# A change to a kernel

A Trainium2 kernel in raw Bass. Each change is traced through the code before it is run; then its result is given, and at the end why.

## The inputs

From the reference program:

~~~python
D_MODEL = 1024
BATCH = 1
SEQ = 512
DEPTH = 2
HEAD_DIM = 64
N_HEADS_A = D_MODEL // HEAD_DIM
WIDTH_A = N_HEADS_A * HEAD_DIM
N_Q_HEADS_B = D_MODEL // HEAD_DIM
N_KV_HEADS_B = 4
GROUP_B = N_Q_HEADS_B // N_KV_HEADS_B
WIDTH_B = N_Q_HEADS_B * HEAD_DIM
KV_WIDTH_B = N_KV_HEADS_B * HEAD_DIM
WINDOW = 128
Q_BLOCK = 128
ROT_DIM = HEAD_DIM // 4
ROPE_THETA = 500000.0
EPS = 1e-6
N_A_LAYERS = DEPTH // 2
N_B_LAYERS = DEPTH - N_A_LAYERS
DEPTH_2 = 1
D_MIX = D_MODEL
HG_HEADS = 4
HG_DK = 128
HG_DV = 128
HG_WIDTH = HG_HEADS * HG_DV
HG_CHUNK = 64
SA_HEADS = 4
SA_HEAD_DIM = 64
SA_WIDTH = SA_HEADS * SA_HEAD_DIM
IDX_HEADS = 8
IDX_DIM = 32
IDX_TOPK_MAX = 256
IDX_TOPK_DIV = 4
CV_WIDTH = D_MIX - HG_WIDTH - SA_WIDTH
CV_WIDTH_FILTER = 31
D_FF = 4 * D_MODEL
N_MOD = 6
NEG_BIG = -1e30
TINY = 1e-30
D_IN = sum(IN_SIZES)
_drawn_inputs = setup_inputs
def setup_inputs(seed=0):
    out = dict(first_inputs(seed))
    for name, value in second_inputs(seed + 1).items():
        if name != "x":
            out[name + "_2"] = value
    return out
def setup_inputs(seed=0):
    import zlib
    import numpy as np
    out = dict(_drawn_inputs(seed))
    spreads = {}
    factors = {'norm_a_g': 7.429,
     'b_forget': 4.405,
     'qnorm_a_g': 8.0,
     'knorm_a_g': 8.0,
     'kv_norm_g': 8.0,
     'knorm_b_g': 8.0,
     'norm_b_g': 8.0,
     'qnorm_b_g': 8.0,
     'sinks': 64.0,
     'norm_mix_w_2': 31.368,
     'hg_onorm_w_2': 64.0,
     'cv_b_2': 200.0,
     'cv_ln_w_2': 200.0,
     'cv_ln_b_2': 200.0,
     'ada_b_2': 7.212,
     'norm_mlp_w_2': 8.0,
     'cv_w_2': 12.502,
     'mlp_w1_2': 7.846,
     'mlp_w2_2': 7.245}
    for name, (base, spread) in spreads.items():
        noise = np.random.default_rng([zlib.crc32(name.encode()), seed]).standard_normal(out[name].shape)
        drawn = base * np.exp(spread * noise) if base else spread * noise
        out[name] = __import__('jax').numpy.asarray(drawn.astype(out[name].dtype))
    for name, factor in factors.items():
        out[name] = (out[name] * factor).astype(out[name].dtype)
    return out
~~~

## The kernel

This version passes the check below. Parts that the changes do not touch are left out, as marked.

~~~python
import math
import numpy as np
import concourse.bass as bass
from concourse import mybir
from contextlib import ExitStack
D = 1024
SEQ = 512
P = 128
KT = D // P
NQ = SEQ // P
DH = 64
WIDTH_A = 1024
EPS = 1e-6
SLOTS = 4
AHEAD = 3
# ... lines 16 to 21 left out
VEC = {}
# ... lines 23 to 30 left out
TURN_PARTS = [6.28125, _second, TWO_PI - 6.28125 - _second]
PI_DOWN = 3.1415925
# ... lines 33 to 42 stand in the diff
        self.slot = (base + j) % SLOTS
        self.of_slot = i * (per // SLOTS) + (base + j) // SLOTS
        self.of_pair = i * (per // 2) + (base + j) // 2
        self.bank = (base + j) % 2
        self.of_bank = i * (per // 2) + (base + j) // 2
# ... lines 48 to 55 left out
def wait(eng, sem, value):
    if not isinstance(value, int) or value > 0:
        eng.wait_ge(sem, value)
# ... lines 59 to 75 left out
        self.eng, self.sem, self.base, self.here, self.i, self.per = eng, sem, 0, 0, 0, 0
# ... lines 77 to 81 left out
def repeated(eng, turns, body, link=None, first=0):
# ... lines 83 to 101 left out
def build(nc, a, out):
# ... lines 103 to 106 left out
    with ctx:
        def sb(name, shape, dt=f32):
            return ctx.enter_context(nc.sbuf_tensor(name, shape, dt))
        sems = {}
        def sem(name):
            counter, base = AFTER.get(name, (name, 0))
            if counter not in sems:
                sems[counter] = ctx.enter_context(nc.semaphore(counter))
            return sems[counter]
        def since(name):
            return AFTER.get(name, (name, 0))[1]
# ... lines 118 to 125 left out
        ident = sb("ident", [P, P])
# ... lines 127 to 139 left out
        cs = sb("cs", [P, 2, SEQ])
        cosb, sinb = cs[:, 0, :], cs[:, 1, :]
        scr = sb("scr", [P, 4096])
# ... lines 143 to 148 left out
        tmp = sb("tmp", [P, 2, SEQ])
        qraw, kraw, vraw = sb("qraw", [P, SEQ]), sb("kraw", [P, SEQ]), sb("vraw", [P, SEQ])
        zraw, th = sb("zraw", [P, SEQ]), sb("th", [P, SEQ])
# ... lines 152 to 155 left out
        og = sb("og", [P, SEQ])
# ... lines 157 to 177 left out
        LOW, ASUM, ASHARE, AFREE = range(4)
        sa = sb("sa", [P, 2, 4, 2, NQ])
        TOP, NEGM, SUM, SINKE, TOTAL, SHARE = range(6)
        bs = sb("bs", [P, 2, 6, 2, NQ])
        MEAN, SQUARE, ROOT, MINUS = range(4)
# ... lines 183 to 185 left out
        sqT, skT, svT = cbias, kd[:, 0:2, :], [vraw[:, :], zraw[:, :]]
        svp = vb[:, :, :, :].rearrange("p a b c -> p (a b c)").rearrange("p (q d) -> p q d", q=NQ)
        ca, cb, cth2 = [rms[:, 1, :], rinv[:, 1, :]], tmp, sq
        TAPS = 30
        cx = scr[:, 3072:4096].rearrange("p (c s) -> p c s", c=2)
# ... lines 191 to 200 stand in the diff
        state = scr[:, 1024:1408].rearrange("p (c k) -> p c k", c=3)
# ... lines 202 to 206 left out
        S = [ctx.enter_context(nc.psum_tensor(f"S{n}", [P, SEQ], f32)) for n in range(2)]
        T = [ctx.enter_context(nc.psum_tensor(f"T{n}", [P, SEQ], f32)) for n in range(2)]
        O = ctx.enter_context(nc.psum_tensor("O", [P, SEQ], f32))
        N = ctx.enter_context(nc.psum_tensor("N", [P, SEQ], f32))
        w_here = [sem(f"w_here{n}") for n in range(2)]
        w_hi, w_lo, gemm_done = sem("w_hi"), sem("w_lo"), sem("gemm_done")
        UA, UOA, UKV, UB, UOB, UI, UH, UOM, UM = 1, 33, 41, 45, 61, 69, 82, 98, 106
# ... lines 214 to 216 left out
        A_ROUND = [[(3, 0, 4 * P)], [(2, 0, 3 * P)], [(1, 0, 2 * P), (0, 2 * P, P)]]
        A_BLOCKS = [[(3, 0), (3, 1), (3, 2), (3, 3)], [(2, 0), (2, 1), (2, 2)], [(1, 0), (1, 1), (0, 0)]]
# ... lines 219 to 228 left out
        KE, QE, LV0 = 0, 1, 2
# ... lines 230 to 264 left out
            sp.wait_ge(sem("a_o"), 24)
# ... lines 266 to 311 left out
        def _(pool):
            g = nc.gpsimd
            link = Link(pool, sem("pool_link"))
            def split_lo(u):
                pool.wait_ge(w_hi, u.n + 1)
                wait(pool, gemm_done, u.n - (SLOTS - 1))
                g.tensor_tensor(wL[:, u.slot], w32[:, u.slot % 2], wH[:, u.slot].bitcast(f32),
                                ALU.subtract).then_inc(w_lo, 1)
            def split_next(u):
                if u.n + AHEAD < NU:
                    split_lo(Unit(u.n + AHEAD))
# ... lines 323 to 336 left out
            for n in range(2):
                pool.wait_ge(sem("cg_softplus"), n + 1)
                link(g.tensor_scalar(cx[:, n, :], cb[:, n, :], 0.0, None, ALU.min))
                g.tensor_tensor(cth2[:, n, :], cx[:, n, :], cth2[:, n, :], ALU.subtract).then_inc(sem("cg_logsig"), 1)
            pool.wait_ge(sem("cg_sigmoid"), 2)
            for k in range(2):
                g.tensor_tensor(cx[:, k, :], ca[k], cth2[:, k, :], ALU.mult).then_inc(sem("conv_in"), 1)
            def add_terms(first, last_):
                for n in range(first, last_):
                    pool.wait_ge(sem("conv_term"), n + 3)
                    wait(pool, sem("conv_added"), n - 1)
# ... lines 348 to 369 stand in the diff
                split_lo(Unit(UH + AHEAD, j))
            for n in range(8):
                split_next(Unit(UOM, n))
# ... lines 373 to 377 left out
        mm = nc.tensor.matmul
        v, s = nc.vector, nc.scalar
        def rsqrt_scalar(link, which, scale, taken, done, mean=None):
            mean = rms[:, which, :] if mean is None else mean
            link(s.activation(rinv[:, which, :], N[:, :], ACT.Ln, bias=epsc[:, 0:1], scale=scale))
            s.activation(mean, N[:, :], ACT.Identity, bias=epsc[:, 0:1], scale=scale).then_inc(taken, 1)
            link(s.activation(rinv[:, which, :], rinv[:, which, :], ACT.Exp, scale=-0.5))
            s.activation(sq[:, which, :], rinv[:, which, :], ACT.Square).then_inc(done, 1)
        def rsqrt_vector(link, which, mean=None, root=None):
# ... lines 387 to 395 left out
        def square(act, key, k, x_ready, before=0):
# ... lines 397 to 402 left out
        def norm_high(act, key, tiles=range(KT)):
            _, _, shift, H, L = NORMS[key]
            for k in tiles:
                act.wait_ge(sem(f"h32_{key}"), k + 1 + since(f"h32_{key}"))
                bias = 0.0 if shift is None else modT[:, shift + k:shift + k + 1]
# ... lines 408 to 458 left out
        FIRST, SECOND = range(KT // 2), range(KT // 2, KT)
        def silu_scalar_1(act, link, ph, n, z, th):
            link(s.activation(th, z, ACT.Abs))
            link(s.activation(th, th, ACT.Exp, scale=-1.0))
            s.activation(th, th, ACT.Ln, bias=1.0).then_inc(sem(f"{ph}_softplus"), 1)
# ... lines 464 to 467 left out
        def silu_scalar_2(act, ph, n, th):
            act.wait_ge(sem(f"{ph}_logsig"), n + 1 + since(f"{ph}_logsig"))
            s.activation(th, th, ACT.Exp).then_inc(sem(f"{ph}_sigmoid"), 1)
# ... lines 471 to 533 left out
            wait(pe, sem("a_logits"), 8 * n + 2 * r)
# ... lines 535 to 541 left out
                last.then_inc(sem("a_scores"), 1)
# ... lines 543 to 547 left out
                dve.wait_ge(sem("a_scores"), 2 * turn + h + 1)
                wait(dve, sem("a_pT"), 2 * turn - 3 + h)
# ... lines 550 to 553 left out
                                           accum_out=sa[:, n % 2, LOW, h, q:q + 1]).then_inc(sem("a_logits"), 1)
# ... lines 555 to 561 left out
                    act.wait_ge(sem("a_logits"), done)
                    part = slot[:, h * 512 + at:h * 512 + at + w]
                    s.activation(part, part, ACT.Exp, bias=sa[:, n % 2, LOW, h, q:q + 1], scale=-1.0,
                                 accum_out=sa[:, n % 2, ASUM, h, q:q + 1]).then_inc(sem("a_exps"), 1)
# ... lines 566 to 569 left out
                pe.wait_ge(sem("a_exps"), 8 * n + 2 * r + (h + 1) * len(A_ROUND[r]))
                wait(pe, sem("a_pT_out"), 2 * turn + h - 1)
# ... lines 572 to 576 left out
                last.then_inc(sem("a_pT"), 1)
        def take_turned_a(act, n, r):
            turn = 3 * n + r
            slot = ringT[:, turn % 2 * 1024:turn % 2 * 1024 + 1024]
            w = len(A_BLOCKS[r]) * P
            for h in range(2):
                act.wait_ge(sem("a_pT"), 2 * turn + h + 1)
                wait(act, sem("a_o"), turn - 1)
                s.activation(slot[:, h * 512:h * 512 + w], T[h][:, 0:w], ACT.Copy).then_inc(sem("a_pT_out"), 1)
        def mix_a(pe, n, r):
            turn = 3 * n + r
            slot = ringT[:, turn % 2 * 1024:turn % 2 * 1024 + 1024]
            if r == 0:
                wait(pe, sem("a_gated"), n)
            pe.wait_ge(sem("a_pT_out"), 2 * turn + 2)
# ... lines 592 to 595 left out
            last.then_inc(sem("a_o"), 1)
        def shares_a(dve, n):
            dve.wait_ge(sem("a_exps"), 8 * n + 8)
            v.reciprocal(sa[:, n % 2, ASHARE], sa[:, n % 2, ASUM]).then_inc(sem("a_share"), 1)
        wide_a = tmp[:, 0, :]
        def widen_a(act, n):
            act.wait_ge(sem("a_share"), n + 1)
            wait(act, sem("a_spread"), n)
            s.activation(wide_a.rearrange("p (q h d) -> p q h d", q=NQ, h=2),
                         sa[:, n % 2, ASHARE].rearrange("p h q -> p q h").unsqueeze(3).broadcast_to((P, NQ, 2, DH)), ACT.Copy
                         ).then_inc(sem("a_wide"), 1)
        def spread_a(pe, n):
            pe.wait_ge(sem("a_wide"), n + 1)
# ... lines 609 to 611 left out
            last.then_inc(sem("a_spread"), 1)
        def gate_a(dve, link, n):
            dve.wait_ge(sem("a_silu"), n + 1)
            wait(dve, sem("a_gated_lo"), n)
            dve.wait_ge(sem("a_o"), 3 * n + 3)
            link(v.tensor_tensor(og[:, :], O[:, :], sg[:, :], ALU.mult))
            dve.wait_ge(sem("a_spread"), n + 1)
            v.tensor_tensor(og[:, :], og[:, :], N[:, :], ALU.mult).then_inc(sem("a_gated"), 1)
        def take_v(act, m):
            u = unit_a(m, 2)
# ... lines 622 to 710 stand in the diff
        def low_c(dve, t):
            dve.wait_ge(sem("a_gated_hi"), 9 + t)
            v.tensor_tensor(lo1[:, 4 + t, :], og[:, :], hi1[:, 4 + t, :].bitcast(f32), ALU.subtract).then_inc(sem("a_gated_lo"), 1)
        def take_az(act, link, n):
# ... lines 715 to 717 left out
            s.activation(zraw[:, :], G[u.bank][:, :], ACT.Copy).then_inc(sem("a_zraw"), 1)
# ... lines 719 to 752 left out
        def exps_b(act, n, r):
            st = bs[:, n % 2]
            act.wait_ge(sem("b_negmax"), 2 * n + r + 1)
            for h in range(2):
                wait(act, sem("b_pT"), 4 * n + 2 * r + h - 1)
                for q, at, w in B_ROUND[r]:
                    s.activation(pb[:, h * 512 + at:h * 512 + at + w], S[h][:, at:at + w], ACT.Exp,
                                 bias=st[:, NEGM, h, q:q + 1], scale=bq[:, n % 2, ROOT, h, q:q + 1],
# ... lines 761 to 876 left out
        def _(pe):
# ... lines 878 to 886 left out
                wait(pe, sem("a_pT_out"), 6 * m - 1)
# ... lines 888 to 1033 left out
            def index_scores(first, last_):
                for n in range(first, last_):
                    q, lo = 1 + n // 8, 32 * (n % 4)
                    wait(pe, sem("i_acc"), n - 3)
                    mm(index_bank(n)[:, 0:(q + 1) * P], iqT[lo:lo + 32, n % 8 // 4, q * P:(q + 1) * P],
                       ik4[lo:lo + 32, 0:(q + 1) * P], start=True, stop=True, tile_position=(lo, 0)).then_inc(sem("i_scores"), 1)
            def gemm_i(n, part=range(KT)):
                gemm(pe, Unit(UI, n), hi2, lo2, mark("i_raw", n - 1), part=part)
            gemm_i(3)
            pe.wait_ge(sem("i_raw"), 3)
            for q in range(NQ):
                last = nc.tensor.transpose(T[0][:, q * P:(q + 1) * P], vraw[:, q * P:(q + 1) * P], ident[:, :])
# ... lines 1046 to 1060 stand in the diff
                for q in range(NQ):
                    last = nc.tensor.transpose(T[n][:, q * P:(q + 1) * P], svT[n][:, q * P:(q + 1) * P], ident[:, :])
# ... lines 1063 to 1069 stand in the diff
                last.then_inc(sem("h_gturn"), 1)
# ... lines 1071 to 1076 stand in the diff
                    pe.wait_ge(sem("h_a0"), t + 1 + since("h_a0"))
                elif j > 4 or t:
                    pe.wait_ge(sem("h_aT"), (7 * t + j - 2 if j > 4 else 7 * t - 1 + j) + since("h_aT"))
                for c in range(3 if j == KE else 4):
                    last = mm(S[j % 2][:, c * P:(c + 1) * P], gT[:, c * P:(c + 1) * P], steps[j], start=True, stop=True)
# ... lines 1082 to 1088 stand in the diff
                for c in range(NQ):
                    if p == 2:
                        last = mm(out_[0:64, c, :], x[:, c * P:c * P + 64], x[:, c * P + 64:(c + 1) * P], start=True, stop=True)
                        continue
                    for b in range(2):
                        at = slice(c * P + 64 * b, c * P + 64 * b + 64)
                        last = mm(out_[64 * b:64 * b + 64, c, :], hk[:, at] if p < 2 else x[:, at],
                                  hq[:, at] if p == 1 else x[:, at], start=True, stop=True)
                last.then_inc(sem("h_products"), 1)
# ... lines 1098 to 1103 stand in the diff
            def turn_h(t):
                pe.wait_ge(sem("h_raw2"), t + 1 + since("h_raw2"))
# ... lines 1106 to 1147 left out
            def gemm_h(t, j, part=range(KT)):
                free = [mark("h_raw2", t) if t else mark("i_raw", 12), mark("h_raw3", t) if t else mark("i_raw", 13),
                        mark("h_klog", t + 1), mark("h_raw1", t + 1)][j]
                gemm(pe, Unit(UH + 4 * t + j), hi2, lo2, free, part=part)
# ... lines 1152 to 1156 left out
            def fill(t, k):
# ... lines 1158 to 1164 left out
                else:
                    if k % 2 == 0:
                        output_m(k // 2 - 2, (4, 5))
                        output_m(k // 2 - 2, (6, 7))
# ... lines 1169 to 1179 stand in the diff
                fill(t, 1)
                diff(t, LV0 + 1)
# ... lines 1182 to 1204 left out
                if t < 3:
# ... lines 1206 to 1244 stand in the diff
            outputs(3)
# ... lines 1246 to 1264 left out
        def _(act):
            link = Link(act, sem("act_link"))
# ... lines 1267 to 1271 left out
            def split_next(u):
                if u.n + AHEAD < NU:
                    split_hi(Unit(u.n + AHEAD))
# ... lines 1275 to 1307 left out
                wait(act, sem("a_logits"), (n - 1) * 8)
# ... lines 1309 to 1431 left out
            norm_high(act, "mix")
# ... lines 1433 to 1446 stand in the diff
                if n < 12:
                    split_next(Unit(UI, n + 1))
            for n in range(3):
                raw(n)
            act.wait_ge(sem("i_raw"), 3)
# ... lines 1452 to 1454 left out
            def terms(first, last_):
                if first == 0:
                    act.wait_ge(sem("conv_in"), 2)
                    for k in range(2):
                        s.activation(cacc[:, k, :], cx[:, k, :], ACT.Identity, scale=tapT[:, 2 * TAPS + k:2 * TAPS + k + 1],
                                     bias=vecT[:, VEC["cv_b_2"] + k:VEC["cv_b_2"] + k + 1]).then_inc(sem("conv_term"), 1)
                for n in range(first, last_):
                    back = TAPS - n // 2
                    wait(act, sem("conv_added"), n - 1)
                    s.activation(term[n % 2][:, 0:SEQ - back], cx[:, n % 2, 0:SEQ - back], ACT.Copy, scale=tapT[:, n:n + 1]
                                 ).then_inc(sem("conv_term"), 1)
            def relu_i(first, last_):
                for n in range(first, last_):
# ... lines 1468 to 1512 stand in the diff
                    act.wait_ge(sem("h_products"), 8 * t + 1 + base)
                elif e == 5:
# ... lines 1515 to 1521 left out
                if e == 0:
                    act.wait_ge(sem("h_g"), t + 1 + since("h_g"))
                    s.activation(decay_at(t, 0), gl, ACT.Exp).then_inc(sem("h_exp"), 1)
# ... lines 1525 to 1532 left out
            def raw_h(t, j, dst, *used):
                u = Unit(UH + 4 * t + j)
                act.wait_ge(gemm_done, u.n + 1)
                wait(act, *used)
                s.activation(dst[:, :], G[u.bank][:, :], ACT.Copy).then_inc(sem(f"h_raw{j}"), 1)
            def forget(t):
                u = Unit(UH + 4 * t)
                act.wait_ge(gemm_done, u.n + 1)
                if t:
                    act.wait_ge(sem("h_k"), t + since("h_k"))
                silu_scalar_1(act, link, "hf", t, G[u.bank][:, :], th[:, :])
            def keys(t):
                act.wait_ge(sem("h_klog"), t + 1 + since("h_klog"))
                if t:
                    act.wait_ge(sem("h_x"), 9 * t + since("h_x"))
                    act.wait_ge(sem("h_products"), 8 * t - 6 + since("h_products"))
                s.activation(hk, klog, ACT.Exp, scale=-1.0).then_inc(sem("h_k"), 1)
            def queries(t):
                raw_h(t, 1, qraw, sem("h_q"), t + since("h_q"))
                act.wait_ge(sem("h_raw1"), t + 1 + since("h_raw1"))
                silu_scalar_1(act, link, "hq", t, qraw[:, :], kraw[:, :])
# ... lines 1554 to 1562 left out
            def gated_h(t):
                act.wait_ge(sem("h_gated"), t + 1 + since("h_gated"))
                s.activation(hi1[:, t, :], og[:, :], ACT.Copy).then_inc(sem("h_gated_hi"), 1)
            def take_ke(t):
                act.wait_ge(sem("h_keT"), t + 1)
                wait(act, sem("h_update"), t + since("h_update"))
                s.activation(keT[:, :, :], T[0][:, 0:384].rearrange("p (c k) -> p c k", c=3), ACT.Copy).then_inc(sem("h_keT_out"), 1)
            def take_first(t):
                act.wait_ge(sem("h_products"), 8 * t + 3 + since("h_products"))
                wait(act, sem("h_o"), t + since("h_o"))
                s.activation(a0, half_of(2)[0:64], ACT.Copy).then_inc(sem("h_a0"), 1)
            def take_hv(t):
                act.wait_ge(sem("h_vturn"), t + 1 + since("h_vturn"))
                wait(act, sem("h_o"), t + since("h_o"))
                s.activation(vp[:, :, :], T[0][:, :].rearrange("p (c k) -> p c k", c=4), ACT.Copy).then_inc(sem("h_v"), 1)
            def split_h(n):
# ... lines 1579 to 1595 stand in the diff
                else:
                    high_c(act, 1)
# ... lines 1598 to 1600 left out
                if t == 3:
                    for k in range(2):
                        act.wait_ge(sem("cv_gated"), k + 1)
                        s.activation(hi1[:, 6 + k, :], cv_th[k], ACT.Copy).then_inc(sem("cv_gated_hi"), 1)
# ... lines 1605 to 1647 left out
                        act.wait_ge(sem("conv_centred"), k + 1)
                        s.activation(csq[:, k, :], cacc[:, k, :], ACT.Square).then_inc(sem("conv_sq"), 1)
# ... lines 1650 to 1667 stand in the diff
            root_h(3)
# ... lines 1669 to 1695 left out
        def _(dve):
            link = Link(dve, sem("dve_link"))
            def split_lo(u):
                dve.wait_ge(w_hi, u.n + 1)
                wait(dve, gemm_done, u.n - (SLOTS - 1))
                v.tensor_tensor(wL[:, u.slot], w32[:, u.slot % 2], wH[:, u.slot].bitcast(f32),
                                ALU.subtract).then_inc(w_lo, 1)
# ... lines 1703 to 1835 left out
            def gates(t):
                u = Unit(UH + 4 * t)
                dve.wait_ge(sem("hf_softplus"), t + 1 + since("hf_softplus"))
                if t:
                    dve.wait_ge(sem("h_exp"), 9 * t - 8 + since("h_exp"))
                    dve.wait_ge(sem("h_gturn"), t + since("h_gturn"))
                v.scalar_tensor_tensor(out=gl, in0=G[u.bank][:, :], scalar=0.0, in1=th[:, :], op0=ALU.min,
                                       op1=ALU.subtract).then_inc(sem("h_g"), 1)
                v.scalar_tensor_tensor(out=klog, in0=G[u.bank][:, :], scalar=0.0, in1=th[:, :], op0=ALU.max,
                                       op1=ALU.add).then_inc(sem("h_klog"), 1)
            def take_g(t):
# ... lines 1847 to 1849 left out
                v.tensor_scalar(gT, T[0][:, :], LN_TINY, None, ALU.max).then_inc(sem("h_gT"), 1)
            def take_sv(n):
                dve.wait_ge(sem("sv_turned"), n + 1)
                v.tensor_copy(svp[:, :, n * P:(n + 1) * P], T[n][:, :].rearrange("p (q d) -> p q d", q=NQ)
                              ).then_inc(sem("sv_out"), 1)
            def queries_1(t):
                silu_vector_1(dve, "hq", t, qraw[:, :], kraw[:, :])
            def queries_2(t):
                dve.wait_ge(sem("hq_sigmoid"), t + 1 + since("hq_sigmoid"))
                if t:
                    dve.wait_ge(sem("h_x"), 9 * t + since("h_x"))
# ... lines 1861 to 1877 stand in the diff
                relu = [S[0], S[1], T[1], O][n % 4][:, 0:w]
                dve.wait_ge(sem("i_relu"), n + 1)
                if h == 0:
                    v.tensor_scalar(part, relu, iwp[:, q, h:h + 1], None, ALU.mult).then_inc(sem("i_acc"), 1)
                else:
# ... lines 1883 to 1910 stand in the diff
                here = decay_at(t, e)
# ... lines 1912 to 1919 left out
                elif x == 3:
                    if t >= 2:
                        dve.wait_ge(sem("h_o"), t - 1 + since("h_o"))
                    v.tensor_tensor(cs[:, t % 2, :], here, hq, ALU.mult).then_inc(sem("h_x"), 1)
# ... lines 1924 to 1981 left out
                                    ).then_inc(sem("cv_gated_lo"), 1)
# ... lines 1983 to 1996 stand in the diff
                joined(t, 0)
# ... lines 1998 to 2023 left out
                if t < 3:
                    gates(t + 1)
                silu_vector_2(dve, "h", t, zraw[:, :], zsig, mark("h_gated", t))
                if t < 3:
# ... lines 2028 to 2035 stand in the diff
            normed_h(3)
# ... lines 2037 to 2124 left out
    turn = np.zeros((P, P), f32)
# ... lines 2126 to 2131 left out
    at = np.arange(P)
# ... lines 2133 to 2136 left out
    at = np.arange(64)
# ... lines 2138 to 2161 left out
~~~

## The check

Each version is built for the chip and then run in the instruction-level simulator with its race detector on. The run must end, and the outputs must be finite and agree with the reference within bounds. A version can fail by a data race, a semaphore race, a deadlock, NaN or inf, wrong values, a read of memory that it has not written, or a refusal by the build. The simulator fills memory that was never written with NaN and refuses most reads of bytes that still belong to an earlier tile.

## Change 1, to the kernel above

~~~diff
--- before.py
+++ after.py
@@ -33,10 +33,12 @@
 TOPK = 128
 SA_SCALE, IDX_SCALE = 64 ** -0.5, 32 ** -0.5
 LN_TINY = math.log(1e-30)
-I_COLUMNS = [2816, 2944, 3072, 3112, 3240, 3368, 3496, 2048, 2176, 2304, 2432, 2560, 2688]
-CONV_I = [0, 2, 4, 6, 8, 10, 12, 14, 16]
-CONV_C = [16, 19, 22, 25, 28, 31, 34]
-CONV_W = [34 + 2 * n for n in range(14)]
+I_COLUMNS = [2816, 2944, 3072, 3112, 3240, 3368, 3496, 2560, 2688, 2048, 2304, 2176, 2432]
+CONV_I = [0, 2, 4, 6, 8]
+CONV_C = [8, 11, 14, 17, 20, 23, 24]
+CONV_W = [24 + 3 * n for n in range(9)] + [50, 52, 54, 56, 58, 60]
+C_TURNS = [(0, 2), (0, 1), (1, 2), (1, 1), (0, 0), (1, 0)]
+C_DONE = [0, 4, 6, 10, 12, 14, 16]
 class Unit:
     def __init__(self, base, j=0, i=0, per=0):
         self.n = i * per + (base + j)
@@ -191,10 +193,10 @@
         cacc, term = cb, ca
         cv_th = ca
         gl, klog = rms[:, 0, :], th[:, :]
-        gT, zsig, hmean = [scr[:, at:at + SEQ] for at in (1408, 1920, 2432)]
+        gT, zsig, hmean = [scr[:, at:at + SEQ] for at in (0, 1920, 2432)]
         csq = cbias
         hk, hq = qkv[:, 0:SEQ], qkv[:, SEQ:2 * SEQ]
-        keT = scr[:, 0:384].rearrange("p (c k) -> p c k", c=3)
+        keT = scr[:, 1408:1792].rearrange("p (c k) -> p c k", c=3)
         aT = scr[:, 512:768].rearrange("p (c k) -> p c k", c=4)
         a0 = scr[0:64, 768:1024].rearrange("p (c k) -> p c k", c=4)
         steps = [flat[:, 1280 + P * n:1280 + P * (n + 1)] for n in range(6)] + [pair1[:, :], turnm[:, :]]
@@ -348,22 +350,23 @@
                     back = TAPS - n // 2
                     g.tensor_tensor(cacc[:, n % 2, back:SEQ], cacc[:, n % 2, back:SEQ], term[n % 2][:, 0:SEQ - back], ALU.add
                                     ).then_inc(sem("conv_added"), 1)
-            for n in range(7, 13):
+            split_next(Unit(UI, 7))
+            split_next(Unit(UI, 8))
+            add_terms(CONV_I[0], CONV_I[1])
+            for n in range(9, 12):
                 split_next(Unit(UI, n))
-                add_terms(CONV_I[n - 7], CONV_I[n - 6])
-            for j in range(2):
+                add_terms(CONV_I[n - 8], CONV_I[n - 7])
+            split_next(Unit(UI, 12))
+            for j in range(4):
                 split_lo(Unit(UH + AHEAD, j))
-                add_terms(CONV_I[j + 6], CONV_I[j + 7])
-            for n in range(6):
-                add_terms(CONV_C[n], CONV_C[n + 1])
-                if n in (2, 4):
-                    split_lo(Unit(UH + AHEAD, n // 2 + 1))
+                add_terms(CONV_C[j], CONV_C[j + 1])
+            add_terms(CONV_C[4], CONV_C[6])
             for n in range(8):
                 if n in (4, 6):
                     split_lo(Unit(UH + AHEAD, n // 2 + 2))
                 add_terms(CONV_W[n], CONV_W[n + 1])
-            for n in range(5):
-                if n % 2 == 0:
+            for n in range(6):
+                if n in (0, 2, 4):
                     split_lo(Unit(UH + AHEAD, n // 2 + 6))
                 add_terms(CONV_W[n + 8], CONV_W[n + 9])
             for j in range(9, 16):
@@ -622,89 +625,91 @@
             act.wait_ge(gemm_done, u.n + 1)
             wait(act, sem("a_vturn"), m)
             s.activation(vraw[:, :], G[u.bank][:, :], ACT.Copy).then_inc(sem("a_vraw"), 1)
-        slotT_c, wide_c = scr[:, 2048:3072], cs[:, 0, :]
-        def slot_c(turn):
-            return scr[:, turn % 2 * 1024:turn % 2 * 1024 + 1024]
-        def scores_c(pe, t, r):
-            wait(pe, sem("a_logits"), 8 * (8 + t) + 2 * r)
+        slotT_c, wide_c = scr[:, 2048:3072], cs
+        def slot_c(k):
+            return scr[:, k % 2 * 1024:k % 2 * 1024 + 1024]
+        def scores_c(pe, k):
+            t, r = C_TURNS[k]
+            pe.wait_ge(sem("i_raw"), 11 + 2 * t)
+            pe.wait_ge(sem("i_acc"), 24)
             for i, (q, at, w) in enumerate(A_ROUND[r]):
                 for h in range(2):
+                    if i == 0 and k:
+                        pe.wait_ge(sem("a_logits"), 64 + C_DONE[k - 1] + (h + 1) * (C_DONE[k] - C_DONE[k - 1]) // 2)
                     lo, hi = h * DH, (h + 1) * DH
                     last = mm(S[h][:, at:at + w], sqT[lo:hi, t, q * P:(q + 1) * P], skT[lo:hi, t, 0:w], start=(i == 0),
                               stop=(i == len(A_ROUND[r]) - 1))
                     if i == len(A_ROUND[r]) - 1:
                         last.then_inc(sem("a_scores"), 1)
-        def logits_c(dve, t, r):
-            n, turn = 8 + t, 24 + 3 * t + r
+        def logits_c(dve, k):
+            t, r = C_TURNS[k]
             for h in range(2):
-                dve.wait_ge(sem("a_scores"), 2 * turn + h + 1)
-                dve.wait_ge(sem("a_pT"), 2 * turn - 3 + h)
+                dve.wait_ge(sem("a_scores"), 48 + 2 * k + h + 1)
+                dve.wait_ge(sem("a_pT"), 45 + 2 * k + h)
                 for q, at, w in A_ROUND[r]:
-                    v.memset(sa[:, n % 2, AFREE, h, q:q + 1], 0.0)
-                    v.tensor_tensor_reduce(out=slot_c(turn)[:, h * 512 + at:h * 512 + at + w], in0=S[h][:, at:at + w],
+                    v.memset(sa[:, t, AFREE, h, q:q + 1], 0.0)
+                    v.tensor_tensor_reduce(out=slot_c(k)[:, h * 512 + at:h * 512 + at + w], in0=S[h][:, at:at + w],
                                            in1=sel[:, A_AT[q]:A_AT[q] + w], scale=-1.0, scalar=HUGE, op0=ALU.add, op1=ALU.min,
-                                           accum_out=sa[:, n % 2, LOW, h, q:q + 1]).then_inc(sem("a_logits"), 1)
-        def exps_c(act, t, r):
-            n, turn = 8 + t, 24 + 3 * t + r
-            done = 8 * n + 2 * r
+                                           accum_out=sa[:, t, LOW, h, q:q + 1]).then_inc(sem("a_logits"), 1)
+        def exps_c(act, k):
+            t, r = C_TURNS[k]
+            done = 64 + C_DONE[k]
             for h in range(2):
                 for q, at, w in A_ROUND[r]:
                     done += 1
                     act.wait_ge(sem("a_logits"), done)
-                    part = slot_c(turn)[:, h * 512 + at:h * 512 + at + w]
-                    s.activation(part, part, ACT.Exp, bias=sa[:, n % 2, LOW, h, q:q + 1], scale=-1.0,
-                                 accum_out=sa[:, n % 2, ASUM, h, q:q + 1]).then_inc(sem("a_exps"), 1)
-        def turn_c(pe, t, r):
-            n, turn = 8 + t, 24 + 3 * t + r
+                    part = slot_c(k)[:, h * 512 + at:h * 512 + at + w]
+                    s.activation(part, part, ACT.Exp, bias=sa[:, t, LOW, h, q:q + 1], scale=-1.0,
+                                 accum_out=sa[:, t, ASUM, h, q:q + 1]).then_inc(sem("a_exps"), 1)
+        def turn_c(pe, k):
+            t, r = C_TURNS[k]
             for h in range(2):
-                pe.wait_ge(sem("a_exps"), 8 * n + 2 * r + (h + 1) * len(A_ROUND[r]))
-                pe.wait_ge(sem("a_pT_out"), 2 * turn + h - 1)
+                pe.wait_ge(sem("a_exps"), 64 + C_DONE[k] + (h + 1) * len(A_ROUND[r]))
+                pe.wait_ge(sem("a_pT_out"), 47 + 2 * k + h)
+                if k == 0:
+                    pe.wait_ge(sem("sv_out"), h + 1)
+                elif k == 5 and h == 0:
+                    pe.wait_ge(sem("h_gT"), 1 + since("h_gT"))
                 for i in range(len(A_BLOCKS[r])):
                     last = nc.tensor.transpose(T[h][:, i * P:(i + 1) * P],
-                                               slot_c(turn)[:, h * 512 + i * P:h * 512 + (i + 1) * P], ident[:, :])
+                                               slot_c(k)[:, h * 512 + i * P:h * 512 + (i + 1) * P], ident[:, :])
                 last.then_inc(sem("a_pT"), 1)
-        def take_turned_c(act, t, r):
-            turn = 24 + 3 * t + r
-            w = len(A_BLOCKS[r]) * P
+        def take_turned_c(act, k):
+            w = len(A_BLOCKS[C_TURNS[k][1]]) * P
             for h in range(2):
-                act.wait_ge(sem("a_pT"), 2 * turn + h + 1)
-                act.wait_ge(sem("a_o"), turn)
+                act.wait_ge(sem("a_pT"), 48 + 2 * k + h + 1)
+                act.wait_ge(sem("a_o"), 24 + k)
                 s.activation(slotT_c[:, h * 512:h * 512 + w], T[h][:, 0:w], ACT.Copy).then_inc(sem("a_pT_out"), 1)
-        def mix_c(pe, t, r):
-            n, turn = 8 + t, 24 + 3 * t + r
-            if r == 0:
-                pe.wait_ge(sem("a_gated"), n)
-            pe.wait_ge(sem("a_pT_out"), 2 * turn + 2)
+        def mix_c(pe, k):
+            t, r = C_TURNS[k]
+            pe.wait_ge(sem("sv_out"), 2)
+            pe.wait_ge(sem("a_pT_out"), 50 + 2 * k)
             for i, (q, kt) in enumerate(A_BLOCKS[r]):
                 for h in range(2):
-                    last = mm(O[h * DH:(h + 1) * DH, q * P:(q + 1) * P], svp[:, kt, (2 * t + h) * DH:(2 * t + h + 1) * DH],
+                    last = mm([O, N][t][h * DH:(h + 1) * DH, q * P:(q + 1) * P],
+                              svp[:, kt, (2 * t + h) * DH:(2 * t + h + 1) * DH],
                               slotT_c[:, h * 512 + i * P:h * 512 + (i + 1) * P], start=(kt == 0), stop=(kt == q))
             last.then_inc(sem("a_o"), 1)
         def shares_c(dve, t):
-            n = 8 + t
-            dve.wait_ge(sem("a_exps"), 8 * n + 8)
-            v.reciprocal(sa[:, n % 2, ASHARE], sa[:, n % 2, ASUM]).then_inc(sem("a_share"), 1)
+            dve.wait_ge(sem("a_exps"), 64 + C_DONE[5 + t])
+            v.reciprocal(sa[:, t, ASHARE], sa[:, t, ASUM]).then_inc(sem("a_share"), 1)
         def widen_c(act, t):
-            n = 8 + t
-            act.wait_ge(sem("a_share"), n + 1)
-            act.wait_ge(sem("a_spread"), n)
-            s.activation(wide_c.rearrange("p (q h d) -> p q h d", q=NQ, h=2),
-                         sa[:, n % 2, ASHARE].rearrange("p h q -> p q h").unsqueeze(3).broadcast_to((P, NQ, 2, DH)), ACT.Copy
+            act.wait_ge(sem("a_share"), 9 + t)
+            s.activation(wide_c[:, t, :].rearrange("p (q h d) -> p q h d", q=NQ, h=2),
+                         sa[:, t, ASHARE].rearrange("p h q -> p q h").unsqueeze(3).broadcast_to((P, NQ, 2, DH)), ACT.Copy
                          ).then_inc(sem("a_wide"), 1)
         def spread_c(pe, t):
-            n = 8 + t
-            pe.wait_ge(sem("a_wide"), n + 1)
-            pe.wait_ge(sem("a_gated"), n)
+            pe.wait_ge(sem("a_wide"), 9 + t)
+            pe.wait_ge(sem("a_pT_out"), 60)
             for q in range(NQ):
-                last = mm(N[:, q * P:(q + 1) * P], wide_c[:, q * P:(q + 1) * P], ident[:, :], start=True, stop=True)
+                last = mm(T[1 - t][:, q * P:(q + 1) * P], wide_c[:, t, q * P:(q + 1) * P], ident[:, :], start=True, stop=True)
             last.then_inc(sem("a_spread"), 1)
         def gate_c(dve, link, t):
-            n = 8 + t
-            dve.wait_ge(sem("a_gated_lo"), n)
-            dve.wait_ge(sem("a_o"), 3 * n + 3)
-            link(v.tensor_copy(og[:, :], O[:, :]))
-            dve.wait_ge(sem("a_spread"), n + 1)
-            v.tensor_tensor(og[:, :], og[:, :], N[:, :], ALU.mult).then_inc(sem("a_gated"), 1)
+            dve.wait_ge(sem("a_gated_lo"), 8 + t)
+            dve.wait_ge(sem("a_o"), 29 + t)
+            link(v.tensor_copy(og[:, :], [O, N][t][:, :]))
+            dve.wait_ge(sem("a_spread"), 9 + t)
+            v.tensor_tensor(og[:, :], og[:, :], T[1 - t][:, :], ALU.mult).then_inc(sem("a_gated"), 1)
         def high_c(act, t):
             act.wait_ge(sem("a_gated"), 9 + t)
             s.activation(hi1[:, 4 + t, :], og[:, :], ACT.Copy).then_inc(sem("a_gated_hi"), 1)
@@ -1046,15 +1051,14 @@
             last.then_inc(sem("iw_turned"), 1)
             pe.wait_ge(sem("ik_here"), 64)
             for k in range(KT):
-                index_scores(2 * k, 2 * k + 2)
+                index_scores(k, k + 1)
                 gemm_i(4, (k,))
-            for k in range(KT):
-                index_scores(16 + k, 17 + k)
-                gemm_i(5, (k,))
-            for n in range(6, 13):
-                gemm_i(n)
+            for n in range(5, 9):
+                for k in range(0, KT, 2):
+                    index_scores(2 * n - 2 + k // 2 + 2 * (n - 5), 2 * n - 1 + k // 2 + 2 * (n - 5))
+                    gemm_i(n, (k, k + 1))
             def turn_sv(n):
-                pe.wait_ge(sem("i_raw"), 12 + n)
+                pe.wait_ge(sem("i_raw"), 8 + n)
                 pe.wait_ge(sem("iw_there"), 1)
                 pe.wait_ge(sem("i_acc"), 24)
                 pe.wait_ge(sem("mod"), 1)
@@ -1063,7 +1067,9 @@
                 last.then_inc(sem("sv_turned"), 1)
             def turn_g(t):
                 pe.wait_ge(sem("h_g"), t + 1 + since("h_g"))
-                if t:
+                if t == 0:
+                    pe.wait_ge(sem("a_pT_out"), 57)
+                else:
                     pe.wait_ge(sem("h_state"), 3 * t + since("h_state"))
                 for c in range(NQ):
                     last = nc.tensor.transpose(T[0][:, c * P:(c + 1) * P], gl[:, c * P:(c + 1) * P], ident[:, :])
@@ -1071,6 +1077,8 @@
             def diff(t, j):
                 if j == KE:
                     pe.wait_ge(sem("h_gT"), t + 1 + since("h_gT"))
+                if t == 0 and j < 2:
+                    pe.wait_ge(sem("a_logits"), 79 + j)
                 if j in (2, 3):
                     pe.wait_ge(sem("h_exp"), 9 * t + j + since("h_exp"))
                 elif j == 4:
@@ -1082,7 +1090,9 @@
                 last.then_inc(sem("h_diff"), 1)
             def product(t, p):
                 pe.wait_ge(sem("h_x"), 9 * t + [2, 2, 3, 5, 6, 7, 8, 9][p] + since("h_x"))
-                if p == 0 and t:
+                if p == 0 and t == 0:
+                    pe.wait_ge(sem("c_gated"), 1 + since("c_gated"))
+                elif p == 0:
                     pe.wait_ge(sem("h_aT"), 7 * t - 5 + since("h_aT"))
                 x = decay_at(t, [0, 0, 3, 4, 5, 6, 7, 8][p])
                 out_ = half_of(p)
@@ -1098,6 +1108,8 @@
             def turn_ke(t):
                 pe.wait_ge(sem("h_x"), 9 * t + 1 + since("h_x"))
                 pe.wait_ge(sem("h_gT"), t + 1 + since("h_gT"))
+                if t == 0:
+                    pe.wait_ge(sem("c_gated"), 2 + since("c_gated"))
                 for c in range(3):
                     last = nc.tensor.transpose(T[0][:, c * P:(c + 1) * P], decay_at(t, 1)[:, c * P:(c + 1) * P], ident[:, :])
                 last.then_inc(sem("h_keT"), 1)
@@ -1169,11 +1181,13 @@
                     else:
                         output_m(k // 2 - 2, (0, 1))
             def window(t):
-                diff(t, KE)
+                if t:
+                    diff(t, KE)
                 if t == 2:
                     conv_sqsum()
                 fill(t, 0)
-                diff(t, QE)
+                if t:
+                    diff(t, QE)
                 diff(t, LV0)
                 if t:
                     outputs(t - 1)
@@ -1206,39 +1220,44 @@
                     turn_g(t + 1)
                 product(t, 7)
                 fill(t, 7)
-            gemm_h(0, 0)
+            gemm_i(9)
             turn_sv(0)
-            gemm_h(0, 1)
             turn_sv(1)
-            pe.wait_ge(sem("sv_out"), 2)
-            scores_c(pe, 0, 0)
+            gemm_i(10)
+            scores_c(pe, 0)
+            gemm_i(11)
+            turn_c(pe, 0)
+            scores_c(pe, 1)
+            gemm_i(12)
+            mix_c(pe, 0)
+            gemm_h(0, 0, FIRST)
+            turn_c(pe, 1)
+            scores_c(pe, 2)
+            gemm_h(0, 0, SECOND)
+            mix_c(pe, 1)
+            gemm_h(0, 1, FIRST)
+            turn_c(pe, 2)
+            scores_c(pe, 3)
+            gemm_h(0, 1, SECOND)
+            mix_c(pe, 2)
             gemm_h(0, 2, FIRST)
-            scores_c(pe, 0, 1)
-            turn_c(pe, 0, 0)
+            turn_c(pe, 3)
+            scores_c(pe, 4)
             gemm_h(0, 2, SECOND)
-            mix_c(pe, 0, 0)
-            scores_c(pe, 0, 2)
-            turn_c(pe, 0, 1)
+            mix_c(pe, 3)
             gemm_h(0, 3, FIRST)
-            mix_c(pe, 0, 1)
-            scores_c(pe, 1, 0)
-            turn_c(pe, 0, 2)
-            mix_c(pe, 0, 2)
+            scores_c(pe, 5)
+            turn_c(pe, 4)
+            pe.wait_ge(sem("steps_here"), 48)
+            turn_g(0)
+            gemm_h(0, 3, SECOND)
+            mix_c(pe, 4)
+            turn_c(pe, 5)
+            diff(0, KE)
+            diff(0, QE)
+            mix_c(pe, 5)
             spread_c(pe, 0)
-            scores_c(pe, 1, 1)
-            turn_c(pe, 1, 0)
-            gemm_h(0, 3, SECOND)
-            mix_c(pe, 1, 0)
-            scores_c(pe, 1, 2)
-            turn_c(pe, 1, 1)
-            mix_c(pe, 1, 1)
-            turn_c(pe, 1, 2)
-            mix_c(pe, 1, 2)
             spread_c(pe, 1)
-            pe.wait_ge(sem("steps_here"), 48)
-            pe.wait_ge(sem("a_pT_out"), 60)
-            pe.wait_ge(sem("a_logits"), 80)
-            turn_g(0)
             for t in range(4):
                 window(t)
             output_m(0, (2,))
@@ -1433,14 +1452,14 @@
             split_next(Unit(UI, 0))
             places = ([(iqT[:, 0, :], 1.0), (iqT[:, 1, :], 1.0), (vraw[:, :], 1.0)] +
                       [(ca[0], 1.0), (ca[1], 1.0), (cb[:, 0, :], 1.0), (cb[:, 1, :], 1.0)] +
-                      [(sqT[:, n, :], SA_SCALE) for n in range(2)] + [(skT[:, n, :], 1.0) for n in range(2)] +
-                      [(svT[n], 1.0) for n in range(2)])
+                      [(svT[n], 1.0) for n in range(2)] + [(sqT[:, 0, :], SA_SCALE), (skT[:, 0, :], 1.0),
+                                                           (sqT[:, 1, :], SA_SCALE), (skT[:, 1, :], 1.0)])
             def raw(n):
                 u = Unit(UI, n)
                 act.wait_ge(gemm_done, u.n + 1)
                 if n == 3:
                     act.wait_ge(sem("lo_mix"), KT + since("lo_mix"))
-                if n == 11:
+                if n == 7:
                     act.wait_ge(sem("iw_turned"), 1)
                     act.wait_ge(sem("ik_here"), 64)
                 s.activation(places[n][0], G[u.bank][:, :], ACT.Copy, scale=places[n][1]).then_inc(sem("i_raw"), 1)
@@ -1468,45 +1487,63 @@
                     act.wait_ge(sem("i_scores"), n + 1)
                     bank = [S[0], S[1], T[1], O][n % 4][:, 0:(n // 8 + 2) * P]
                     s.activation(bank, bank, ACT.Relu, scale=IDX_SCALE).then_inc(sem("i_relu"), 1)
-            relu_i(0, 16)
+            relu_i(0, 8)
             raw(4)
-            relu_i(16, 24)
+            relu_i(8, 12)
             raw(5)
+            act.wait_ge(sem("i_raw"), 6)
+            silu_scalar_1(act, link, "cg", 0, cb[:, 0, :], cth2[:, 0, :])
+            relu_i(12, 16)
             raw(6)
             act.wait_ge(sem("i_raw"), 7)
-            for k in range(2):
-                silu_scalar_1(act, link, "cg", k, cb[:, k, :], cth2[:, k, :])
+            silu_scalar_1(act, link, "cg", 1, cb[:, 1, :], cth2[:, 1, :])
+            relu_i(16, 20)
+            raw(7)
             for k in range(2):
                 silu_scalar_2(act, "cg", k, cth2[:, k, :])
-            for n in range(7, 13):
-                raw(n)
-                terms(CONV_I[n - 7], CONV_I[n - 6])
+            relu_i(20, 24)
+            raw(8)
+            terms(CONV_I[0], CONV_I[1])
+            raw(9)
+            terms(CONV_I[1], CONV_I[2])
+            raw(10)
+            exps_c(act, 0)
+            terms(CONV_I[2], CONV_I[3])
+            raw(11)
+            take_turned_c(act, 0)
+            terms(CONV_I[3], CONV_I[4])
             def attend_c():
-                exps_c(act, 0, 0)
+                exps_c(act, 1)
+                raw(12)
+                split_h(0)
                 terms(CONV_C[0], CONV_C[1])
-                take_turned_c(act, 0, 0)
-                exps_c(act, 0, 1)
+                take_turned_c(act, 1)
+                forget(0)
+                split_h(1)
+                exps_c(act, 2)
+                terms(CONV_C[1], CONV_C[2])
+                take_turned_c(act, 2)
+                queries(0)
+                split_h(2)
+                exps_c(act, 3)
+                terms(CONV_C[2], CONV_C[3])
+                take_turned_c(act, 3)
+                silu_scalar_2(act, "hq", 0, kraw[:, :])
+                keys(0)
                 raw_h(0, 2, vraw, sem("sv_turned"), 1)
-                terms(CONV_C[1], CONV_C[2])
-                take_turned_c(act, 0, 1)
-                exps_c(act, 0, 2)
-                terms(CONV_C[2], CONV_C[3])
-                split_h(2)
+                split_h(3)
+                terms(CONV_C[3], CONV_C[5])
+                exps_c(act, 4)
+                take_turned_c(act, 4)
+                raw_h(0, 3, zraw, sem("sv_turned"), 2)
+                exps_c(act, 5)
+                act.wait_ge(sem("a_scores"), 60)
+                decay(0, 0)
+                take_turned_c(act, 5)
                 widen_c(act, 0)
-                take_turned_c(act, 0, 2)
-                exps_c(act, 1, 0)
-                terms(CONV_C[3], CONV_C[4])
-                take_turned_c(act, 1, 0)
-                high_c(act, 0)
-                exps_c(act, 1, 1)
-                terms(CONV_C[4], CONV_C[5])
-                split_h(3)
-                raw_h(0, 3, zraw, sem("sv_turned"), 2)
-                take_turned_c(act, 1, 1)
-                exps_c(act, 1, 2)
+                decay(0, 1)
                 widen_c(act, 1)
                 terms(CONV_C[5], CONV_C[6])
-                take_turned_c(act, 1, 2)
             def decay(t, e):
                 base = since("h_products")
                 if e == 4:
@@ -1579,17 +1616,18 @@
                 split_hi(Unit(UH + AHEAD + n))
             def window(t):
                 def conv_terms(slot):
-                    if t < 2 and 8 * t + slot < 13:
+                    if t < 2 and 8 * t + slot < len(CONV_W) - 1:
                         terms(CONV_W[8 * t + slot], CONV_W[8 * t + slot + 1])
                 if t:
                     queries(t)
-                decay(t, 1)
-                if t:
+                    decay(t, 1)
                     split_h(4 * t + 2)
                 conv_terms(0)
                 if t:
                     silu_scalar_2(act, "hq", t, kraw[:, :])
                 decay(t, 2)
+                if t == 0:
+                    high_c(act, 0)
                 decay(t, 3)
                 if t:
                     square_h(t - 1)
@@ -1650,18 +1688,7 @@
                 if t == 2:
                     for k in range(2):
                         silu_scalar_2(act, "cv", k, cv_th[k])
-            act.wait_ge(sem("i_acc"), 24)
-            forget(0)
-            split_h(0)
-            terms(CONV_I[6], CONV_I[7])
-            queries(0)
-            split_h(1)
-            terms(CONV_I[7], CONV_I[8])
-            silu_scalar_2(act, "hq", 0, kraw[:, :])
-            keys(0)
             attend_c()
-            act.wait_ge(sem("a_scores"), 60)
-            decay(0, 0)
             for t in range(4):
                 window(t)
             square_h(3)
@@ -1861,17 +1888,7 @@
                     dve.wait_ge(sem("h_products"), 8 * t - 6 + since("h_products"))
                 v.scalar_tensor_tensor(out=hq, in0=qraw[:, :], scalar=P ** -0.5, in1=kraw[:, :], op0=ALU.mult,
                                        op1=ALU.mult).then_inc(sem("h_q"), 1)
-            def between(n):
-                if n == 4:
-                    gates(0)
-                if n == 6:
-                    take_sv(0)
-                if n == 10:
-                    take_sv(1)
-                    queries_1(0)
-                if n == 13:
-                    queries_2(0)
-            for n in range(24):
+            def accumulate(n):
                 q, h = 1 + n // 8, n % 8
                 w = (q + 1) * P
                 part = sel[:, A_AT[q]:A_AT[q] + w]
@@ -1883,28 +1900,39 @@
                     dve.wait_ge(sem("i_acc"), n)
                     v.scalar_tensor_tensor(out=part, in0=relu, scalar=iwp[:, q, h:h + 1], in1=part, op0=ALU.mult,
                                            op1=ALU.add).then_inc(sem("i_acc"), 1)
+            def between(q, n):
+                if q == 1:
+                    accumulate(8 + n)
+                elif q == 2:
+                    if n in (3, 4):
+                        take_sv(n - 3)
+                    elif n == 9:
+                        logits_c(dve, 0)
+                elif n == 0:
+                    logits_c(dve, 1)
+                elif n == 4:
+                    logits_c(dve, 2)
+                elif n == 8:
+                    gates(0)
+                elif n == 9:
+                    logits_c(dve, 3)
+                elif n == 11:
+                    queries_1(0)
+                elif n == 14:
+                    queries_2(0)
+            for n in range(8):
+                accumulate(n)
             for q in range(1, NQ):
                 part = sel[:, A_AT[q]:A_AT[q] + (q + 1) * P]
                 own = sel[:, A_AT[q] + q * P:A_AT[q] + (q + 1) * P]
                 dve.wait_ge(sem("i_acc"), 8 * q)
                 link(v.tensor_tensor(own, own, causal, ALU.add))
                 for n in range(TOPK // 8):
-                    if q == 3:
-                        between(n)
                     link(v.max(best[:, n % 2, :], part))
                     link(v.match_replace(part, best[:, n % 2, :], part, -HUGE))
+                    between(q, n)
                 link(v.tensor_scalar(part, part, -HUGE, -NEG, ALU.is_equal, ALU.mult))
                 link(v.tensor_scalar(part, part, NEG, None, ALU.add))
-            for r in range(3):
-                logits_c(dve, 0, r)
-            shares_c(dve, 0)
-            logits_c(dve, 1, 0)
-            gate_c(dve, link, 0)
-            logits_c(dve, 1, 1)
-            low_c(dve, 0)
-            logits_c(dve, 1, 2)
-            shares_c(dve, 1)
-            gate_c(dve, link, 1)
             q4 = lambda x: x.rearrange("p (c k) -> p c k", c=4)
             def operand(t, x):
                 e = [1, 0, 3, 2, 4, 5, 6, 7, 8][x]
@@ -1983,14 +2011,14 @@
             def window(t):
                 if t:
                     queries_1(t)
-                operand(t, 0)
+                    operand(t, 0)
                 if t:
                     joined(t - 1, 7)
                 if t == 3:
                     conv_gate()
                 if t:
                     queries_2(t)
-                operand(t, 1)
+                    operand(t, 1)
                 operand(t, 2)
                 operand(t, 3)
                 operand(t, 4)
@@ -2028,8 +2056,18 @@
                     take_g(t + 1)
                 if t == 1:
                     conv_centre()
+            logits_c(dve, 4)
+            logits_c(dve, 5)
+            dve.wait_ge(sem("a_pT"), 58)
             link(v.memset(scr[:, 512:768], 0.0))
             take_g(0)
+            shares_c(dve, 0)
+            shares_c(dve, 1)
+            operand(0, 0)
+            gate_c(dve, link, 0)
+            operand(0, 1)
+            low_c(dve, 0)
+            gate_c(dve, link, 1)
             for t in range(4):
                 window(t)
             joined(3, 7)
~~~

### Trace

1. The hunks in order.
- Constants: `I_COLUMNS` permuted; `CONV_I`/`CONV_C`/`CONV_W` recut; new `C_TURNS`, `C_DONE`.
- Scratch: `gT` to scr 0:512, `keT` to scr 1408:1792.
- Pool: order of `split_next`, `split_lo`, `add_terms`.
- C helpers: indexed by k; O for t=0, N for t=1; spreads go to `T[1 - t]`; `wide_c` takes both halves of `cs`.
- PE: index scores interleaved with `gemm_i`; `turn_sv` waits for another `i_raw` count; `turn_g`, `diff`, `product`, `turn_ke` get t=0 waits; new prologue order.
- ACT: `places` permuted, `relu_i` split, `attend_c` rewritten, `high_c(act, 0)` in the window.
- DVE: `between`, `accumulate`, new tail with `operand(0, 0)` and `operand(0, 1)`.

2. Do columns still match places? Formerly units 7..12 were sq (2048, 2176), sk (2304, 2432), sv (2560, 2688). Now 7, 8 carry 2560, 2688 to `svT`; 9 carries 2048 to sqT0; 10 carries 2304 to skT0; 11 carries 2176 to sqT1; 12 carries 2432 to skT1. `pe.wait_ge(sem("i_raw"), 11 + 2 * t)` gives 11 and 13, and `8 + n` gives 8 and 9 for the turns. The guard for `vraw` moved to `if n == 7`. All agree.

3. Conv counts. ACT issues 0,2,4,6,8, then 8,11,14,17,23 and 23,24, then 24..48 by 3 and 50..60 by 2. `CONV_W` has 15 entries, so 14 intervals; pool does 8 + 6, ending at 60 = 2*TAPS. ACT allows `8 * t + slot < 14`. Slot 5 of t=1 must be called in a left-out line; slots reach 7 for t=0 by the same function.

4. Index scores. n=5, k=0..6 gives 8..11; n=6 gives 12..15; n=7 16..19; n=8 20..23. ACT relus 0..7, raw 4, 8..11, raw 5, 12..15, raw 6, 16..19, raw 7, 20..23, raw 8. Score 15 needs `i_acc` 12, hence relu 12, already before raw 5. DVE does 0..7 first, then `accumulate(8 + n)` for n=0..15 within q=1, reaching 24. `accumulate` has its own local `part`, and it touches sel for q=2,3 while top-k works on q=1. No cycle.

5. Does pool stall the splits? It splits UI+10 after `conv_in`; that needs `cg_sigmoid` 2, which ACT issues after raw 7, and gemm 7 needs only UI+7. UI+12 comes after `add_terms(0, 2)`, whose terms follow raw 8. UH+3 needs `split_h(0)` (after raw 12) and gemm_done 82, which `gemm_i(12)` gives. UH+4, 5, 6 need `split_h(1..3)`, placed after forget, queries and raw_h(0,2). Each is met without the later pool work.

6. `C_DONE`. Rounds 2,1,2,1,0,0 give 4,2,4,2,2,2 logits: 0,4,6,10,12,14,16. For k=1 the S waits are 66 and 68; k=3 gives 72 and 74; k=5 gives 77 and 78. Each is the end of head h of turn k-1. Slot reuse: `a_pT` 45+2k+h is head h of k-2. `slotT_c` is single, and `a_o` 24+k is mix k-1. T reuse `a_pT_out` 47+2k+h is head h of k-1. Shares wait 78 for t=0 (last turn k=4) and 80 for t=1.

7. Could logits read an unfinished mask? k=0 (q=1,0) runs in q=2; k=1 (q=2) runs in q=3 at n=0; k=4 (q=3) follows the loop. `link(...)` followed directly by a dependent reader, as in `gate_a` and `rsqrt_scalar`, shows that the link waits after its instruction. The final `link(v.tensor_scalar(part, part, NEG...` therefore precedes k=4's read.

8. PSUM accumulation in `mix_c`. Turn 0 runs (1,0),(1,1),(0,0) with start at kt=0; each q group closes before the next start on those quadrants. A first_mm clears only bits, so finished columns stay, and heads are in different quadrants. By the Trainium skill's PSUM page interleaved t is safe: t=0 uses O, t=1 uses N.

9. Prologue tail for a cycle. PE: scores 5, turn 4, turn_g (needs `a_pT_out` 57, ACT take 4), gemm_h(0,3) second half, mix 4 (58), turn 5. Turn 5 head 0 needs `h_gT`: DVE passes logits 5 (a_scores 60), waits `a_pT` 58, memsets, takes g. ACT passes raw_h(0,3) after that gemm, exps 5, decay 0, take 5 (`a_o` 29 from mix 4). Diffs need `a_logits` 79, 80. Mix 5 needs 60. Spread 0 needs `a_wide` 9, after shares 0. Widen 1 follows `decay(0, 1)`, fed by diff KE, which is ahead of both spreads. No circle.

10. DVE tail: `low_c(0)` waits `a_gated_hi` 9, now issued after `decay(0, 2)`. That needs diff QE, which is ahead of both spreads, and, earlier on ACT, widen 1, after shares 1, which DVE issued earlier. Gate 0 needs spread 0 only. This closes, with `fill(0, 0)` unseen.

11. Overlaps in scr. `gT` at 0:512 and the memset 512:768 lie in slot 0, last read by turn 4; `dve.wait_ge(sem("a_pT"), 58)` covers both heads. `keT` 1408:1792 lies in slot 1, last read by turn 5; `take_ke` follows `turn_ke`, later on PE. T[0] under spread 1 is free by `a_pT_out` 60 and the `h_gT` wait. `cs[:, 0]` is rewritten by operand(0,3), after gate 0 waited for `a_spread` 9; `cs[:, 1]` likewise after gate 1.

12. New waits on `sem("c_gated")`, 1 and 2 plus since. Does anything increment it? Printed lines increment `a_gated`; `sem` resolves names through `AFTER`, whose entries are left out and unchanged. If `c_gated` maps to `a_gated` at 8, the waits mean gate 0 and gate 1 exactly. If the name is absent, PE hangs at `turn_ke(0)`. The deciding line is not printed.

13. `decay(0, 1)` and operand(0,0) may now run before mix 5 has read `svp`. Whether `decay_at(0, 1)` shares those bytes is left out. `decay(0, 0)` keeps its `a_scores` 60 guard. The location of `best` relative to scr, now written during top-k, is also unprinted, as is the SP gate behind the earlier `steps_here` wait.

14. Weighing: every printed count, slot and bank hand-over agrees, and the three-engine order runs through. The riskiest new access is spread 1 into T[0], closed by `pe.wait_ge(sem("a_pT_out"), 60)` with the `h_gT` wait and, for the next writer, `c_gated` 2. What remains is the unseen alias for `c_gated` (a hang) and unseen buffer placement (a race). The forecast is a pass.

Verdict before the run: it passes the check (chance of passing: 66 in 100).

### Result

The version passed the check. It also gave the right result on a Trainium2 chip.

## Why change 1 passed

A near version failed with a data race:

~~~text
RaceCondition: Single-core race (core 0)
READ(tmp) without proper synchronization with prior op WRITE(tmp) which is Activation instruction #705, but this READ is only synchronized with Activation instructions through #698.
Prior Instruction I-9062 : ACT Activation wait:S[gemm_done]>=75 out=[dt.float32@tmp_set:[[1024, 128], [1, 512]]] in=[dt.float32@G0_set:[[512, 128], [1, 512]], 0, 1, 0] func=ActivationFunctionType.Copy  update:S[i_raw]++1
Current Instruction I-9066 : ACT Activation out=[dt.float32@sq_set:[[1024, 128], [1, 512]]] in=[dt.float32@tmp_set:[[1024, 128], [1, 512]], 0, 1, 0] func=ActivationFunctionType.Abs  update:S[act_link]++1
~~~

From that version to this one:

~~~diff
--- before.py
+++ after.py
@@ -1453,6 +1453,6 @@
             places = ([(iqT[:, 0, :], 1.0), (iqT[:, 1, :], 1.0), (vraw[:, :], 1.0)] +
                       [(ca[0], 1.0), (ca[1], 1.0), (cb[:, 0, :], 1.0), (cb[:, 1, :], 1.0)] +
-                      [(sqT[:, n, :], SA_SCALE) for n in range(2)] + [(skT[:, n, :], 1.0) for n in range(2)] +
-                      [(svT[n], 1.0) for n in range(2)])
+                      [(svT[n], 1.0) for n in range(2)] + [(sqT[:, 0, :], SA_SCALE), (skT[:, 0, :], 1.0),
+                                                           (sqT[:, 1, :], SA_SCALE), (skT[:, 1, :], 1.0)])
             def raw(n):
                 u = Unit(UI, n)
@@ -1492,7 +1492,9 @@
             relu_i(8, 12)
             raw(5)
+            act.wait_ge(sem("i_raw"), 6)
             silu_scalar_1(act, link, "cg", 0, cb[:, 0, :], cth2[:, 0, :])
             relu_i(12, 16)
             raw(6)
+            act.wait_ge(sem("i_raw"), 7)
             silu_scalar_1(act, link, "cg", 1, cb[:, 1, :], cth2[:, 1, :])
             relu_i(16, 20)
@@ -2065,4 +2067,5 @@
             gate_c(dve, link, 0)
             operand(0, 1)
+            low_c(dve, 0)
             gate_c(dve, link, 1)
             for t in range(4):
~~~

`silu_scalar_1` begins by reading `cb[:, 0, :]`, which is in `tmp`, just after `raw(5)` writes it on the same engine. Before the change, `act.wait_ge(sem("i_raw"), 7)` stood ahead of both gate halves and covered `raw(5)` and `raw(6)`. The change splits the halves, so each needs its own wait: `act.wait_ge(sem("i_raw"), 6)` after `raw(5)`, and 7 after `raw(6)`. Only the raw calls are printed as raising `i_raw`, so 6 means that `raw(5)` has completed.

The message names this pair. Unit 69 + 5 = 74 explains `gemm_done>=75` on the Copy into `tmp`; the next printed use is the Abs from `tmp` into `sq`. The Abs was synchronized with Activation instructions only through #698, while the write is #705. The near version lacks both waits; the missing 6 is the pair reported. That the second half would race likewise without the 7 is likely, but not run.

The deciding rule comes from the message: issue order on ScalarE does not order a read after a write. The Trainium skill's VectorE page agrees in part: it reports a ScalarE accumulator output read stale as the next op's `scale`, without a semaphore. The version with the waits also ran correctly on the chip.

The trace in hindsight. The forecast was right, but no step examined the access that the near run shows to be fragile. Step 4 places raw 5 and raw 6 among the relus and never asks what orders the Abs after `raw(5)`; step 5 reaches only `cg_sigmoid`. Step 14 calls "spread 1 into T[0]" the riskiest new access, while the near version raced on `tmp`. No number is false: the S waits 66, 68, 72, 74, 77, 78, the 14 conv intervals and the shares at 78 and 80 recount correctly. Steps 3, 10, 12 and 13 rested on left-out lines, and step 7 inferred what `link` does. The pass settles the doubts about `c_gated`, the later conv slots and the `decay_at` and `best` placement for this version.

To carry over. When a change splits a loop whose halves shared one completion wait, check that each half's first read on ScalarE still has a wait that counts the write it reads, even if the same engine wrote it.
